# A change to a kernel

A Trainium2 kernel in Tile for eight cores. Each change is traced through the code before it is run; then its result is given, and at the end why.

## The inputs

From the reference program:

~~~python
D_MODEL = 1024
BATCH = 1
SEQ = 512
DEPTH = 1
MIX_WIDTH = D_MODEL
CONV_WIDTH = D_MODEL // 2
CONV_GROUPS = 8
CONV_GROUP_DIM = CONV_WIDTH // CONV_GROUPS
CONV_KSIZE = 31
GMLP_WIDTH = MIX_WIDTH - CONV_WIDTH
GMLP_HEADS = 8
GMLP_HEAD_DIM = GMLP_WIDTH // GMLP_HEADS
CHUNK = 128
N_GROUPS = 4
EXPERTS_PER_GROUP = 8
N_EXPERTS = N_GROUPS * EXPERTS_PER_GROUP
TOP_K_INNER = 2
D_EXPERT = D_MODEL // 4
N_MOD = 6
EPS = 1e-6
kernel_name = "hybrid_conv_gmlp_hmoe_block"
_drawn_inputs = setup_float32
def setup_float32(seed: int = 0) -> dict:
    key = jax.random.key(0)
    ks = jax.random.split(key, 24)
    f32 = jnp.float32
    L, D = DEPTH, D_MODEL
    n = lambda k, shape, s: jax.random.normal(k, shape, f32) * s
    return {
        "x": n(ks[0], (BATCH, SEQ, D), 1.0),
        "c": n(ks[1], (BATCH, D), 1.0),
        "w_ada": n(ks[2], (L, D, N_MOD * D), 0.5 * D ** -0.5),
        "b_ada": n(ks[3], (L, N_MOD * D), 0.01),
        "g_mix": 1.0 + n(ks[4], (L, D), 0.02),
        "w_in": n(ks[5], (L, D, 2 * MIX_WIDTH), D ** -0.5),
        "conv_w": n(ks[6], (L, CONV_KSIZE, CONV_WIDTH), CONV_KSIZE ** -0.5),
        "conv_b": n(ks[7], (L, CONV_WIDTH), 0.01),
        "conv_ln_g": 1.0 + n(ks[8], (L, CONV_GROUPS, CONV_GROUP_DIM), 0.02),
        "conv_ln_b": n(ks[9], (L, CONV_GROUPS, CONV_GROUP_DIM), 0.01),
        "sgu_ln_g": 1.0 + n(ks[10], (L, GMLP_HEADS, GMLP_HEAD_DIM), 0.02),
        "sgu_ln_b": n(ks[11], (L, GMLP_HEADS, GMLP_HEAD_DIM), 0.01),
        "sgu_w": n(ks[12], (L, GMLP_HEADS, CHUNK, CHUNK), CHUNK ** -0.5),
        "sgu_b": 1.0 + n(ks[13], (L, GMLP_HEADS, CHUNK), 0.1),
        "w_out": n(ks[14], (L, MIX_WIDTH, D), MIX_WIDTH ** -0.5),
        "g_ffn": 1.0 + n(ks[15], (L, D), 0.02),
        "w_coarse": n(ks[16], (L, D, N_GROUPS), D ** -0.5),
        "b_coarse": n(ks[17], (L, N_GROUPS), 0.01),
        "w_fine": n(ks[18], (L, N_GROUPS, D, EXPERTS_PER_GROUP), D ** -0.5),
        "b_fine": n(ks[19], (L, N_GROUPS, EXPERTS_PER_GROUP), 0.01),
        "w_gate": n(ks[20], (L, N_EXPERTS, D, D_EXPERT), D ** -0.5),
        "w_up": n(ks[21], (L, N_EXPERTS, D, D_EXPERT), D ** -0.5),
        "w_down": n(ks[22], (L, N_EXPERTS, D_EXPERT, D), D_EXPERT ** -0.5),
        "g_final": 1.0 + n(ks[23], (D,), 0.02),
    }
def setup_float32(seed=0):
    import zlib
    import numpy as np
    out = dict(_drawn_inputs(seed))
    spreads = {}
    factors = {'b_ada': 4.465,
     'g_mix': 7.957,
     'conv_b': 8.0,
     'conv_ln_g': 8.0,
     'conv_ln_b': 64.0,
     'sgu_ln_g': 8.0,
     'sgu_ln_b': 8.0,
     'sgu_b': 3.194,
     'g_ffn': 5.961,
     'b_coarse': 8.0,
     'b_fine': 8.0,
     'g_final': 8.541}
    for name, (base, spread) in spreads.items():
        noise = np.random.default_rng([zlib.crc32(name.encode()), seed]).standard_normal(out[name].shape)
        drawn = base * np.exp(spread * noise) if base else spread * noise
        out[name] = __import__('jax').numpy.asarray(drawn.astype(out[name].dtype))
    for name, factor in factors.items():
        out[name] = (out[name] * factor).astype(out[name].dtype)
    return out
def setup_inputs():
    return {k: jnp.asarray(v).astype(jnp.bfloat16) for k, v in setup_float32(0).items()}
~~~

## The kernel

This version passes the check below.

~~~python
from concourse import mybir
import concourse.bass as bass
F32 = mybir.dt.float32
BF = mybir.dt.bfloat16
F16 = mybir.dt.float16
ALU = mybir.AluOpType
ACT = mybir.ActivationFunctionType
AX = mybir.AxisListType
GROUPS = [list(range(8))]
ALL8 = ("core_a", "core_b", "hbm")
EPS = 1e-6
W = 96
WIN = (0, 32, 128, 160)
CAP = 64
FULL = 128
WIDE = 1.3359375
def input_shard_spec():
    return {
        "c": (None, ALL8),
        "w_ada": (None, ALL8, None),
        "conv_w": (None, None, ALL8),
        "conv_b": (None, ALL8),
        "conv_ln_g": (None, ALL8, None),
        "conv_ln_b": (None, ALL8, None),
        "sgu_ln_g": (None, ALL8, None),
        "sgu_ln_b": (None, ALL8, None),
        "sgu_w": (None, ALL8, None, None),
        "sgu_b": (None, ALL8, None),
    }
def kernel(tc, ins, outs):
    nc = tc.nc
    with tc.sbuf_pool(name="sb", bufs=1) as P, tc.psum_pool(name="ps", bufs=8) as PP:
        with tc.manual_schedule(engines={mybir.EngineType.PE, mybir.EngineType.Activation, mybir.EngineType.DVE, mybir.EngineType.SP}):
            body(tc, nc, P, PP, ins, outs)
def body(tc, nc, P, PP, ins, outs):
    V, A, T, G, SP = nc.vector, nc.scalar, nc.tensor, nc.gpsimd, nc.sync
    def ps(shape, dt=F32):
        return PP.tile(shape, dt, name="ps", tag="p")
    def exchange(dst, src, stream, **pattern):
        with tc.collective(replica_groups=GROUPS, shared_outs=[dst], sems=1, stream=stream) as cc:
            (r,) = cc.sems
            inc = cc.remote_dma_broadcast_einops(dst, src, remote_sem=r, **pattern)
            cc.wait_inc(r, inc, acquire=[dst])
    def after(later, first):
        tc.add_manual_dep(later.ins, first.ins.name, mybir.DependencyInfo(mybir.DependencyClass.Sync, mybir.DependencyReason.DATA), reason="order")
    c_sb = P.tile([128, 1], BF, name="c_sb")
    SP.dma_start(out=c_sb[:], in_=ins["c"][0].unsqueeze(1))
    ada = P.tile([128, 6144], BF, name="ada", tag="t4")
    SP.dma_start(out=ada[:, 0:2048], in_=ins["w_ada"][0, :, 0:2048])
    stA = P.tile([128, 128], BF, name="stA")
    A.dma_start(out=stA[0:48, :], in_=ins["b_ada"][0].rearrange("(a b) -> a b", b=128))
    A.dma_start(out=stA[48:56, :], in_=ins["g_mix"][0].rearrange("(a b) -> a b", b=128))
    x_sb = P.tile([128, 4, 1024], BF, name="x_sb", tag="t1")
    xv = ins["x"][0].rearrange("(a p) d -> p a d", p=128)
    for h in range(2):
        SP.dma_start(out=x_sb[:, 2 * h:2 * h + 2, :], in_=xv[:, 2 * h:2 * h + 2, :])
    identf = P.tile([128, 128], F32, name="identf")
    V.memset(identf[:], 1.0)
    G.affine_select(out=identf[:], in_=identf[:], pattern=[[1, 128]], compare_op=ALU.is_equal, fill=0.0, base=0, channel_multiplier=-1)
    stB = P.tile([128, 128], BF, name="stB")
    V.memset(stB[:], 0.0)
    G.dma_start(out=stB[0:31, 0:64], in_=ins["conv_w"][0])
    sw = P.tile([128, 128], BF, name="sw")
    G.dma_start(out=sw[:], in_=ins["sgu_w"][0, 0])
    betab = P.tile([128, 64], BF, name="betab")
    G.dma_start(out=betab[:], in_=ins["sgu_ln_b"][0, 0].partition_broadcast(128))
    sb_row = P.tile([1, 128], BF, name="sb_row")
    G.dma_start(out=sb_row[:], in_=ins["sgu_b"][0])
    cb_row = P.tile([1, 64], BF, name="cb_row")
    G.dma_start(out=cb_row[:], in_=ins["conv_b"][0:1, :])
    G.dma_start(out=stB[31:32, 0:64], in_=ins["conv_ln_g"][0])
    G.dma_start(out=stB[32:33, 0:64], in_=ins["conv_ln_b"][0])
    G.dma_start(out=stB[31:32, 64:128], in_=ins["sgu_ln_g"][0])
    stC = P.tile([8, 128], BF, name="stC")
    brow = P.tile([1, 36], BF, name="brow")
    gfr = P.tile([64, 1024], BF, name="gfr")
    sg = P.tile([128, 1], F32, name="sg")
    A.activation(sg[:], c_sb[:], ACT.Sigmoid)
    A.dma_start(out=stC[:], in_=ins["g_ffn"][0].rearrange("(a b) -> a b", b=128))
    A.dma_start(out=brow[:, 0:4], in_=ins["b_coarse"][0:1, :])
    A.dma_start(out=brow[:, 4:36], in_=ins["b_fine"][0:1].rearrange("o g e -> o (g e)"))
    ones = P.tile([128, 128], BF, name="ones")
    V.memset(ones[:], 1.0)
    wz = P.tile([128, 512], BF, name="wz")
    V.memset(wz[:], 0.0)
    def warm(n):
        p = ps([128, 512])
        for i in range(n):
            T.matmul(p[:], lhsT=wz[:, 0:128], rhs=wz[:], start=True, stop=True)
    warm(8)
    mhalf = P.tile([128, 4], F32, name="mhalf")
    V.memset(mhalf[:], -0.5)
    ident = P.tile([128, 128], BF, name="ident")
    V.tensor_copy(out=ident[:], in_=identf[:])
    ca = P.tile([128, 1], F32, name="ca")
    V.tensor_tensor(out=ca[:], in0=sg[:], in1=c_sb[:], op=ALU.mult)
    chl = P.tile([128, 2], BF, name="chl")
    V.tensor_copy(out=chl[:, 0:1], in_=ca[:])
    V.tensor_tensor(out=chl[:, 1:2], in0=ca[:], in1=chl[:, 0:1], op=ALU.subtract)
    stp = ps([128, 56], BF)
    T.transpose(stp[:], stA[0:56, :], ident[0:56, 0:56])
    cols1 = P.tile([128, 56], F32, name="cols1")
    V.tensor_copy(out=cols1[:], in_=stp[:])
    ident16 = P.tile([128, 128], F16, name="ident16")
    V.tensor_copy(out=ident16[:], in_=identf[:])
    ident2 = P.tile([128, 64], F32, name="ident2")
    V.tensor_tensor(out=ident2[:], in0=identf[:, 0:64], in1=identf[:, 64:128], op=ALU.add)
    def partial_mm(lo, n, name):
        p = ps([128, n, 2])
        for m in range(n):
            T.matmul(p[:, m, :], lhsT=ada[:, (lo + m) * 128:(lo + m + 1) * 128], rhs=chl[:], start=True, stop=True)
        return p
    def partial_send(p, n, name, stream):
        mine = P.tile([128, n], F32, name=name + "_mine")
        red = V.tensor_reduce(out=mine[:], in_=p[:], axis=AX.X, op=ALU.add)
        every = P.tile([128, 8, n], F32, name=name + "_every")
        exchange(every[:], mine[:], stream, repeat="R p m -> S p R m")
        return every, red
    def partial_sum(every, lo, n, name):
        mod = P.tile([128, n], F32, name=name)
        V.tensor_reduce(out=mod[:], in_=every[:].rearrange("p r m -> p m r"), axis=AX.X, op=ALU.add)
        V.tensor_tensor(out=mod[:], in0=mod[:], in1=cols1[:, lo:lo + n], op=ALU.add)
        return mod
    pmod1 = partial_mm(0, 16, "mod1")
    every1, red1 = partial_send(pmod1, 16, "mod1", "s0")
    pid = SP.partition_id()
    vpid = V.partition_id()
    wi = P.tile([128, 8, 4, 64], BF, name="wi", tag="u0")
    wiv = ins["w_in"][0].rearrange("(k p) (s c) -> p k s c", p=128, s=4)
    for slot, s in ((0, 0), (1, 1), (2, 3), (3, 2)):
        d = SP.dma_start(out=wi[:, :, slot, :], in_=wiv[:, :, s, bass.ds(pid * 64, 64)])
        if slot == 1:
            after(d, red1)
    SP.dma_start(out=ada[:, 2048:6144], in_=ins["w_ada"][0, :, 2048:6144])
    wrb = P.tile([128, 8, 36], BF, name="wrb")
    wo = P.tile([128, 8, 1024], BF, name="wo", tag="wo")
    wg = P.tile([128, 4, 8, 256], BF, name="wg")
    wu = P.tile([128, 4, 8, 256], BF, name="wu")
    wd = P.tile([128, 4, 2, 1024], BF, name="wd")
    SP.dma_start(out=wrb[:, :, 0:4], in_=ins["w_coarse"][0].rearrange("(k p) g -> p k g", p=128))
    for g in range(4):
        SP.dma_start(out=wrb[:, :, 4 + 8 * g:12 + 8 * g], in_=ins["w_fine"][0, g].rearrange("(k p) e -> p k e", p=128))
    wo_d, ex_d = [], []
    SP.dma_start(out=gfr[:], in_=ins["g_final"][:].partition_broadcast(64))
    for h in range(2):
        wo_d.append(SP.dma_start(out=wo[64 * h:64 * h + 64], in_=ins["w_out"][0, 512 * h:512 * h + 512].rearrange("(r p) n -> p r n", p=64)))
    for e in range(4):
        ex_d.append(SP.dma_start(out=wg[:, e], in_=ins["w_gate"][0, bass.ds(pid + 8 * e, 1)].rearrange("e (k p) f -> p (e k) f", p=128)))
        ex_d.append(SP.dma_start(out=wu[:, e], in_=ins["w_up"][0, bass.ds(pid + 8 * e, 1)].rearrange("e (k p) f -> p (e k) f", p=128)))
        ex_d.append(SP.dma_start(out=wd[:, e], in_=ins["w_down"][0, bass.ds(pid + 8 * e, 1)].rearrange("e (k p) f -> p (e k) f", p=128)))
    xT = P.tile([128, 8, 512], BF, name="xT", tag="t2")
    ssx = P.tile([128, 4], F32, name="ssx")
    junk = P.tile([128, 2, 1024], BF, name="junk", tag="u1")
    def xsq(a, eng):
        if eng is A:
            A.activation(junk[:, 0, :], x_sb[:, a, :], ACT.Square, accum_out=ssx[:, a:a + 1])
        else:
            eng.scalar_tensor_tensor(out=junk[:, 1, :], in0=x_sb[:, a, :], scalar=1.0, in1=x_sb[:, a, :], op0=ALU.mult, op1=ALU.mult, accum_out=ssx[:, a:a + 1])
    vx = P.tile([128, 4], F32, name="vx")
    rsx = P.tile([128, 4], F32, name="rsx")
    rsb = P.tile([128, 512], F32, name="rsb")
    def xT_half(h):
        for kk in range(2):
            p = ps([128, 4, 256], BF)
            for j in range(4):
                for a in range(2):
                    T.transpose(p[:, j, a * 128:(a + 1) * 128], x_sb[:, 2 * h + a, (4 * kk + j) * 128:(4 * kk + j + 1) * 128], ident[:])
            if kk:
                A.copy(xT[:, 4 * kk:4 * kk + 4, h * 256:(h + 1) * 256], p[:])
            else:
                V.tensor_copy(out=xT[:, 4 * kk:4 * kk + 4, h * 256:(h + 1) * 256], in_=p[:])
    def x_rs(h):
        c = slice(2 * h, 2 * h + 2)
        V.tensor_scalar(vx[:, c], ssx[:, c], 1.0 / 1024, EPS, op0=ALU.mult, op1=ALU.add)
        G.tensor_tensor(out=rsx[:, c], in0=vx[:, c], in1=mhalf[:, 0:2], op=ALU.pow)
    def x_rsb(h):
        prb = ps([128, 256])
        for a in range(2):
            T.matmul(prb[:, a * 128:(a + 1) * 128], lhsT=rsx[:, 2 * h + a:2 * h + a + 1].to_broadcast([128, 128]), rhs=identf[:], start=True, stop=True)
        A.copy(rsb[:, 256 * h:256 * h + 256], prb[:])
    xsq(0, A)
    warm(2)
    xT_half(0)
    warm(4)
    xsq(1, V)
    xsq(2, A)
    xT_half(1)
    warm(4)
    x_rs(0)
    mod1 = partial_sum(every1, 0, 16, "mod1")
    s1 = P.tile([128, 8], F32, name="s1")
    V.scalar_tensor_tensor(out=s1[:], in0=mod1[:, 8:16], scalar=1.0, in1=cols1[:, 48:56], op0=ALU.add, op1=ALU.mult)
    sh1 = P.tile([128, 8, 2], BF, name="sh1")
    V.tensor_copy(out=sh1[:, :, 0], in_=mod1[:, 0:8])
    V.tensor_tensor(out=sh1[:, :, 1], in0=mod1[:, 0:8], in1=sh1[:, :, 0], op=ALU.subtract)
    whl = P.tile([128, 8, 2, 256], BF, name="whl", tag="t3")
    wiF = wi[:].rearrange("p k s c -> p k (s c)")
    cz = P.tile([128, 2], F32, name="cz")
    def w_hi(eng, t, k):
        cs = slice(t * 128, (t + 1) * 128)
        if eng is A:
            A.activation(whl[:, k, 0, cs], wiF[:, k, cs], ACT.Copy, scale=s1[:, k:k + 1])
        else:
            V.tensor_scalar(whl[:, k, 0, cs], wiF[:, k, cs], s1[:, k:k + 1], None, op0=ALU.mult)
    def w_lo(eng, t, k):
        cs = slice(t * 128, (t + 1) * 128)
        eng.scalar_tensor_tensor(out=whl[:, k, 1, cs], in0=wiF[:, k, cs], scalar=s1[:, k:k + 1], in1=whl[:, k, 0, cs], op0=ALU.mult, op1=ALU.subtract)
    def w_lo_pool(t):
        cs = slice(t * 128, (t + 1) * 128)
        tmp = P.tile([128, 3, 128], F32, name=f"wtmp{t}")
        G.tensor_tensor(out=tmp[:], in0=wiF[:, 5:8, cs], in1=s1[:, 5:8].unsqueeze(2).to_broadcast([128, 3, 128]), op=ALU.mult)
        G.tensor_tensor(out=whl[:, 5:8, 1, cs], in0=tmp[:], in1=whl[:, 5:8, 0, cs], op=ALU.subtract)
    w_hi(V, 0, 5)
    w_hi(V, 0, 0)
    for k in range(5):
        if k < 4:
            w_hi(V, 0, k + 1)
        w_lo(V, 0, k)
    w_hi(A, 0, 6)
    w_hi(A, 0, 7)
    w_lo_pool(0)
    def zc(t):
        pc = ps([128, 2])
        for k in range(8):
            T.matmul(pc[:], lhsT=wiF[:, k, t * 128:(t + 1) * 128], rhs=sh1[:, k, :], start=(k == 0), stop=(k == 7))
        return pc
    def zmm(t, h):
        p = ps([128, 256])
        for k in range(8):
            for hl in range(2):
                T.matmul(p[:], lhsT=whl[:, k, hl, t * 128:(t + 1) * 128], rhs=xT[:, k, 256 * h:256 * h + 256], start=(k == 0 and hl == 0), stop=(k == 7 and hl == 1))
        return p
    yc = P.tile([128, 544], F16, name="yc")
    V.memset(yc[:, 0:30], 0.0)
    sgm = P.tile([64, 512], F32, name="sgm")
    gvu = P.tile([128, 512], F32, name="gvu")
    z1 = P.tile([128, 512], F32, name="z1")
    z2 = P.tile([128, 512], F32, name="z2")
    def z1_ev(h, p):
        s = slice(256 * h, 256 * h + 256)
        V.tensor_tensor(out=z1[:, s], in0=p[:], in1=rsb[:, s], op=ALU.mult)
        A.activation(sgm[:, s], z1[64:128, s], ACT.Sigmoid, bias=cz[64:128, 0:1])
    def yc_ev(h):
        s = slice(256 * h, 256 * h + 256)
        V.scalar_tensor_tensor(out=yc[0:64, 30 + 256 * h:286 + 256 * h], in0=z1[0:64, s], scalar=cz[0:64, 0:1], in1=sgm[:, s], op0=ALU.add, op1=ALU.mult)
        V.tensor_copy(out=yc[64:128, 29 + 256 * h:285 + 256 * h], in_=yc[0:64, 30 + 256 * h:286 + 256 * h])
    def z2_ev(h, p):
        s = slice(256 * h, 256 * h + 256)
        V.tensor_tensor(out=z2[:, s], in0=p[:], in1=rsb[:, s], op=ALU.mult)
        A.activation(gvu[:, s], z2[:, s], ACT.Gelu_apprx_tanh, bias=cz[:, 1:2])
    pc = zc(0)
    x_rsb(0)
    xsq(3, A)
    p1a = zmm(0, 0)
    V.tensor_reduce(out=cz[:, 0:1], in_=pc[:], axis=AX.X, op=ALU.add)
    x_rs(1)
    for k in range(8):
        w_hi(A, 1, k)
    swm = P.tile([128, 128], BF, name="swm")
    G.affine_select(out=swm[:], in_=sw[:], pattern=[[-1, 128]], compare_op=ALU.is_ge, fill=0.0, base=0, channel_multiplier=1)
    V.tensor_copy(out=stB[0:31, 64:128], in_=stB[0:31, 0:64])
    stq = ps([128, 56], BF)
    T.transpose(stq[:, 0:40], stB[0:40, :], ident[0:40, 0:40])
    T.transpose(stq[:, 40:48], stC[:], ident[0:8, 0:8])
    pw = ps([128, 128], BF)
    T.transpose(pw[:], swm[:], ident[:])
    cols2 = P.tile([128, 48], F32, name="cols2")
    V.tensor_copy(out=cols2[:], in_=stq[:, 0:48])
    wt = P.tile([128, 16], F32, name="wt")
    V.memset(wt[:], 0.0)
    V.tensor_copy(out=wt[0:64, :], in_=cols2[0:64, 0:31:2])
    V.tensor_copy(out=wt[64:128, 0:15], in_=cols2[64:128, 1:31:2])
    dg = P.tile([128, 16, 64], BF, name="dg")
    G.tensor_tensor(out=dg[:], in0=ident2[:].unsqueeze(1).to_broadcast([128, 16, 64]), in1=wt[:].unsqueeze(2).to_broadcast([128, 16, 64]), op=ALU.mult)
    swT = P.tile([128, 128], BF, name="swT")
    V.tensor_copy(out=swT[:], in_=pw[:])
    z1_ev(0, p1a)
    p1b = zmm(0, 1)
    for k in range(5):
        w_lo(V, 1, k)
    w_lo_pool(1)
    yc_ev(0)
    x_rsb(1)
    z1_ev(1, p1b)
    yc_ev(1)
    pb2 = ps([128, 128])
    T.matmul(pb2[64:128, :], lhsT=betab[:], rhs=swT[:], start=True, stop=False)
    T.matmul(pb2[64:128, :], lhsT=ones[0:1, 0:64], rhs=sb_row[:], start=False, stop=True)
    b2 = P.tile([128, 128], F32, name="b2")
    V.tensor_copy(out=b2[64:128], in_=pb2[64:128])
    def group_norm(p, out, nm, act=False):
        st = P.tile([128, 2, 6], F32, name="bnst" + nm)
        mv = P.tile([128, 2, 2], F32, name="bnmv" + nm)
        for a in range(2):
            V.bn_stats(out=st[:, a, :], in_=p[:, a, :])
        for a in range(2):
            V.bn_aggr(out=mv[:, a, :], in_=st[:, a, :])
        ve = P.tile([128, 2], F32, name="bnve" + nm)
        V.tensor_scalar(ve[:], mv[:, :, 1], EPS, None, op0=ALU.add)
        rs = P.tile([128, 2], F32, name="bnrs" + nm)
        G.tensor_tensor(out=rs[:], in0=ve[:], in1=mhalf[:, 0:2], op=ALU.pow)
        if act:
            nb = P.tile([128, 2], F32, name="bnnb" + nm)
        def apply():
            if act:
                V.scalar_tensor_tensor(out=nb[:], in0=mv[:, :, 0], scalar=-1.0, in1=rs[:], op0=ALU.mult, op1=ALU.mult)
            for a in range(2):
                if act:
                    A.activation(out[:, a, :], p[:, a, :], ACT.Identity, bias=nb[:, a:a + 1], scale=rs[:, a:a + 1])
                else:
                    V.tensor_scalar(out[:, a, :], p[:, a, :], mv[:, a, 0:1], rs[:, a:a + 1], op0=ALU.subtract, op1=ALU.mult)
        return apply
    yT = P.tile([128, 512], F32, name="yT")
    ysend = P.tile([128, 8, 2, 64], BF, name="ysend")
    vh = P.tile([128, 4, 64], F16, name="vh")
    mx = P.tile([128, 4, 128], F32, name="mx")
    ch = P.tile([128, 4, 64], F32, name="ch")
    def v_norm(h):
        pv = ps([128, 2, 64])
        for a in range(2):
            T.transpose(pv[:, a, :], gvu[0:64, (2 * h + a) * 128:(2 * h + a + 1) * 128], identf[0:64, 0:64])
        return group_norm(pv, vh[:, 2 * h:2 * h + 2, :], f"v{h}")
    def conv(h):
        pcv = ps([128, 2, 64])
        for a_ in range(2):
            a = 2 * h + a_
            T.matmul(pcv[:, a_, :], lhsT=ones[0:1, :], rhs=cb_row[:], start=True, stop=False)
            for i in range(16):
                T.matmul(pcv[:, a_, :], lhsT=yc[:, a * 128 + 2 * i:a * 128 + 2 * i + 128] if i < 15 else yc[0:64, a * 128 + 30:a * 128 + 158],
                         rhs=dg[:, i, :] if i < 15 else dg[0:64, 15, :], start=False, stop=(i == 15))
        return pcv
    def sgu(h):
        s = slice(256 * h, 256 * h + 256)
        pm = ps([128, 2, 128])
        for a in range(2):
            T.matmul(pm[64:128, a, :], lhsT=vh[:, 2 * h + a, :], rhs=swT[:], start=True, stop=True)
        V.scalar_tensor_tensor(out=mx[64:128, 2 * h:2 * h + 2], in0=pm[64:128], scalar=cols2[64:128, 31:32],
                               in1=b2[64:128].unsqueeze(1).to_broadcast([64, 2, 128]), op0=ALU.mult, op1=ALU.add)
        V.tensor_tensor(out=yT[64:128, s], in0=mx[64:128, 2 * h:2 * h + 2].rearrange("p a t -> p (a t)"), in1=gvu[64:128, s], op=ALU.mult)
        yTv = yT[64:128, s].rearrange("p (s q) -> p s q", s=4)
        hi, lo = ysend[64:128, 4 * h:4 * h + 4, 0, :], ysend[64:128, 4 * h:4 * h + 4, 1, :]
        A.copy(hi, yTv)
        return lambda: V.tensor_tensor(out=lo, in0=yTv, in1=hi, op=ALU.subtract)
    def conv_out(h):
        s = slice(256 * h, 256 * h + 256)
        pct = ps([128, 256])
        for a in range(2):
            T.transpose(pct[0:64, a * 128:(a + 1) * 128], ch[:, 2 * h + a, :], identf[:])
        yTv = yT[0:64, s].rearrange("p (s q) -> p s q", s=4)
        hi, lo = ysend[0:64, 4 * h:4 * h + 4, 0, :], ysend[0:64, 4 * h:4 * h + 4, 1, :]
        A.activation(hi, pct[0:64].rearrange("p (s q) -> p s q", s=4), ACT.Silu, bias=cols2[0:64, 32:33], scale=cols2[0:64, 31:32])
        A.activation(yT[0:64, s], pct[0:64], ACT.Silu, bias=cols2[0:64, 32:33], scale=cols2[0:64, 31:32])
        return lambda: V.tensor_tensor(out=lo, in0=yTv, in1=hi, op=ALU.subtract)
    pc0 = conv(0)
    pc = zc(1)
    p2a = zmm(1, 0)
    V.tensor_reduce(out=cz[:, 1:2], in_=pc[:], axis=AX.X, op=ALU.add)
    ap_c0 = group_norm(pc0, ch[:, 0:2, :], "c0", True)
    pmod2 = partial_mm(16, 32, "mod2")
    z2_ev(0, p2a)
    ap_c0()
    p2b = zmm(1, 1)
    every2, red2 = partial_send(pmod2, 32, "mod2", "s6")
    after(wo_d[1], red2)
    ap_v0 = v_norm(0)
    z2_ev(1, p2b)
    pre = P.tile([128, 1], F32, name="pre")
    A.activation(pre[:], mhalf[:, 0:1], ACT.Silu)
    pc1 = conv(1)
    ap_v0()
    ap_v1 = v_norm(1)
    lo_c0 = conv_out(0)
    ap_c1 = group_norm(pc1, ch[:, 2:4, :], "c1", True)
    ap_v1()
    warm(4)
    ap_c1()
    lo_s0 = sgu(0)
    lo_s1 = sgu(1)
    lo_c1 = conv_out(1)
    lo_c0()
    lo_s0()
    lo_s1()
    mod2 = partial_sum(every2, 16, 32, "mod2")
    s2 = P.tile([128, 8], F32, name="s2")
    V.scalar_tensor_tensor(out=s2[:], in0=mod2[:, 16:24], scalar=1.0, in1=cols2[:, 40:48], op0=ALU.add, op1=ALU.mult)
    sh2 = mod2[:, 8:16]
    g12 = P.tile([128, 8], F32, name="g12")
    V.tensor_tensor(out=g12[:], in0=mod2[:, 0:8], in1=s2[:], op=ALU.mult)
    wr = P.tile([128, 8, 36], F32, name="wr")
    V.tensor_copy(out=wr[:], in_=wrb[:])
    onesf = P.tile([1, 64], F32, name="onesf")
    V.memset(onesf[:], 1.0)
    browf = P.tile([1, 36], F32, name="browf")
    V.tensor_copy(out=browf[:], in_=brow[:])
    lo_c1()
    prc = ps([64, 36])
    for k in range(8):
        T.matmul(prc[:], lhsT=mod2[:, 8 + k:9 + k].to_broadcast([128, 64]), rhs=wr[:, k, :], start=(k == 0), stop=False)
    T.matmul(prc[:], lhsT=onesf[:], rhs=browf[:], start=False, stop=True)
    yr = P.tile([128, 8, 2, 64], BF, name="yr")
    exchange(yr[:], ysend[:], "s1", rearrange="R p S h q -> S p R h q")
    xTo = P.tile([128, 8, 64], F32, name="xTo")
    V.tensor_copy(out=xTo[:], in_=xT[:, :, bass.ds(vpid * 64, 64)])
    xs2 = P.tile([128, 8, 64], F32, name="xs2")
    V.tensor_tensor(out=xs2[:], in0=xTo[:], in1=s2[:].unsqueeze(2).to_broadcast([128, 8, 64]), op=ALU.mult)
    warm(4)
    rc = P.tile([64, 36], F32, name="rc")
    V.tensor_copy(out=rc[:], in_=prc[:])
    tri = P.tile([128, 128], BF, name="tri")
    G.memset(tri[:], 1.0)
    G.affine_select(out=tri[:], in_=tri[:], pattern=[[1, 128]], compare_op=ALU.is_ge, fill=0.0, base=0, channel_multiplier=-1)
    iota16 = P.tile([128, 256], F16, name="iota16")
    G.iota(iota16[:], pattern=[[1, 256]], base=1, channel_multiplier=0, allow_small_or_imprecise_dtypes=True)
    iotap = P.tile([128, 2], F32, name="iotap")
    G.iota(iotap[:], pattern=[[128, 2]], base=1, channel_multiplier=1, allow_small_or_imprecise_dtypes=True)
    gcst = P.tile([128, 4, 4], F32, name="gcst")
    sgn = P.tile([128, 4, 4], F32, name="sgn")
    rks = P.tile([128, 4, 5], F32, name="rks")
    V.memset(rks[:], -float(CAP))
    rnd = P.tile([128, 1], F32, name="rnd")
    V.memset(rnd[:], -float(CAP))
    steps = P.tile([128, 7], F32, name="steps")
    for k in range(7):
        V.memset(steps[:, k:k + 1], WIDE * CAP * (k + 1) + 0.5)
    for g, b in enumerate((0.0, 129.0, 128.0, 257.0)):
        V.memset(gcst[:, :, g:g + 1], b)
        V.memset(sgn[:, :, g:g + 1], -1.0 if g % 2 else 1.0)
    hd = P.tile([128, 4, 2, 128], BF, name="hd")
    V.memset(hd[:], 0.0)
    selq = P.tile([128, 16], F32, name="selq")
    V.tensor_reduce(out=selq[:], in_=identf[:].rearrange("p (r q) -> p q r", q=16), axis=AX.X, op=ALU.add)
    sel = P.tile([128, 4, 64], BF, name="sel")
    V.memset(sel[:], 0.0)
    for i in range(4):
        V.tensor_copy(out=sel[:, i, i:64:4], in_=selq[:])
    x1 = P.tile([128, 8, 64], F32, name="x1")
    at = P.tile([128, 8, 64], F32, name="at")
    ab = P.tile([128, 8, 64], BF, name="ab")
    al = P.tile([128, 4, 64], BF, name="al")
    sq = P.tile([128, 8, 64], BF, name="sq")
    hh = P.tile([128, 2, 4, 512], BF, name="hh")
    pss = ps([64, 1])
    pl = ps([64, 36])
    def wout(h):
        for j in range(4):
            if h and j == 2:
                post(0)()
            m = 4 * h + j
            pm = ps([128, 64])[:]
            for r in range(8):
                for hl in range(2):
                    mm = T.matmul(pm, lhsT=wo[:, r, m * 128:(m + 1) * 128], rhs=yr[:, r, hl, :], start=(r == 0 and hl == 0), stop=(r == 7 and hl == 1))
                    if m == 0 and r == 0 and hl == 0:
                        first = mm
            V.scalar_tensor_tensor(out=x1[:, m, :], in0=pm, scalar=mod2[:, m:m + 1], in1=xTo[:, m, :], op0=ALU.mult, op1=ALU.add)
            V.scalar_tensor_tensor(out=at[:, m, :], in0=pm, scalar=g12[:, m:m + 1], in1=xs2[:, m, :], op0=ALU.mult, op1=ALU.add)
            if m == 3:
                A.activation(sq[:, 0:4], x1[:, 0:4], ACT.Square)
                A.copy(ab[:, 0:4], at[:, 0:4])
                G.tensor_tensor(out=al[:], in0=at[:, 0:4], in1=ab[:, 0:4], op=ALU.subtract)
            if m == 6:
                A.activation(sq[:, 4:7], x1[:, 4:7], ACT.Square)
            if m == 7:
                A.activation(sq[:, 7], x1[:, 7], ACT.Square)
                A.copy(ab[:, 4:8], at[:, 4:8])
        return first if h == 0 else None
    def plmm(k):
        T.matmul(pl[:], lhsT=at[:, k, :], rhs=wr[:, k, :], start=False, stop=(k == 7))
    def post(h):
        ha = P.tile([64, 512], BF, name=f"ha{h}")
        if h:
            for k in range(4):
                T.matmul(pl[:], lhsT=ab[:, k, :], rhs=wrb[:, k, :], start=(k == 0), stop=False)
                T.matmul(pl[:], lhsT=al[:, k, :], rhs=wrb[:, k, :], start=False, stop=False)
            plmm(4)
            plmm(5)
            for k in range(8):
                T.matmul(pss[:], lhsT=sq[:, k, :], rhs=ones[:, 0:1], start=(k == 0), stop=(k == 7))
            plmm(6)
            plmm(7)
        p = ps([64, 512], BF)
        for j in range(4):
            T.transpose(p[:, j * 128:(j + 1) * 128], ab[:, 4 * h + j, :], ident[:])
        A.copy(ha[:], p[:])
        return lambda: exchange(hh[:, h], ha[:], f"h{h}", repeat="R (q i) d -> S (R q) i d", sizes=dict(i=4))
    first_wo = wout(0)
    wout(1)
    send_h1 = post(1)
    def small(n, name):
        return P.tile([64, n], F32, name=name)
    ve2 = small(1, "ve2")
    ve2_i = V.tensor_scalar(ve2[:], pss[:], 1.0 / 1024, EPS, op0=ALU.mult, op1=ALU.add)
    gt = P.tile([64, 8, 5], F32, name="gt")
    rs2 = small(1, "rs2")
    G.tensor_tensor(out=rs2[:], in0=ve2[:], in1=mhalf[0:64, 0:1], op=ALU.pow)
    V.tensor_copy(out=gt[:, :, 4], in_=rs2[:].to_broadcast([64, 8]))
    L = P.tile([64, 36], F32, name="L")
    V.scalar_tensor_tensor(out=L[:], in0=pl[:], scalar=rs2[:], in1=rc[:], op0=ALU.mult, op1=ALU.add)
    cm = small(1, "cm")
    V.tensor_reduce(out=cm[:], in_=L[:, 0:4], axis=AX.X, op=ALU.max)
    oh = small(4, "oh")
    oh_i = V.tensor_scalar(oh[:], L[:, 0:4], cm[:], None, op0=ALU.is_equal)
    fm = P.tile([64, 8, 4], F32, name="fm")
    V.tensor_tensor(out=fm[:], in0=L[:, 4:36].rearrange("p (g e) -> p e g", g=4), in1=oh[:].unsqueeze(1).to_broadcast([64, 8, 4]), op=ALU.mult)
    fs = small(8, "fs")
    V.tensor_reduce(out=fs[:], in_=fm[:], axis=AX.X, op=ALU.add)
    top = small(8, "top")
    V.max(out=top[:], in_=fs[:])
    msk = small(8, "msk")
    V.tensor_scalar(msk[:], fs[:], top[:, 1:2], None, op0=ALU.is_ge)
    gt_i = V.tensor_tensor(out=gt[:, :, 0:4], in0=msk[:].unsqueeze(2).to_broadcast([64, 8, 4]), in1=oh[:].unsqueeze(1).to_broadcast([64, 8, 4]), op=ALU.mult)
    gr = P.tile([128, 4, 5], F32, name="gr")
    exchange(gr[:], gt[:], "s3", rearrange="R (q i) S g -> S (R q) i g", sizes=dict(i=4))
    send_h1()
    irs = small(1, "irs")
    V.tensor_tensor(out=irs[:], in0=ve2[:], in1=rs2[:], op=ALU.mult)
    cd = small(4, "cd")
    V.tensor_scalar(cd[:], L[:, 0:4], cm[:], None, op0=ALU.subtract)
    ct = small(4, "ct")
    A.activation(ct[:], cd[:], ACT.Tanh, scale=0.5)
    d21 = small(1, "d21")
    V.tensor_tensor(out=d21[:], in0=top[:, 1:2], in1=top[:, 0:1], op=ALU.subtract)
    t21 = small(1, "t21")
    A.activation(t21[:], d21[:], ACT.Tanh, scale=0.5)
    num = small(4, "num")
    V.tensor_scalar(num[:], ct[:], 1.0, None, op0=ALU.add)
    den = small(4, "den")
    V.tensor_scalar(den[:], ct[:], -1.0, 1.0, op0=ALU.mult, op1=ALU.add)
    V.reciprocal(den[:], den[:])
    sm = small(1, "sm")
    V.scalar_tensor_tensor(out=num[:], in0=num[:], scalar=1.0, in1=den[:], op0=ALU.mult, op1=ALU.mult, accum_out=sm[:])
    for d in ex_d[4:6]:
        after(d, first_wo)
    for d in ex_d[6:8]:
        after(d, gt_i)
    pg = small(1, "pg")
    ph = small(1, "ph")
    w12 = small(2, "w12")
    ia = small(8, "ia")
    ib = small(8, "ib")
    gt2 = P.tile([64, 8, 4], F32, name="gt2")
    mks = P.tile([128, 4, 4], BF, name="mks")
    mk_i = V.tensor_tensor(out=mks[:], in0=gr[:, :, 0:4], in1=sgn[:], op=ALU.mult)
    V.tensor_scalar(ph[:], t21[:], 0.5, 0.5, op0=ALU.mult, op1=ALU.add)
    V.reciprocal(pg[:], sm[:])
    V.tensor_scalar(pg[:], pg[:], irs[:], None, op0=ALU.mult)
    cnt6 = P.tile([128, 4, 6], BF, name="cnt6")
    G.tensor_tensor(out=cnt6[:, :, 0:2], in0=gr[:, :, 0:4:2], in1=gr[:, :, 1:4:2], op=ALU.add)
    G.tensor_scalar(cnt6[:, :, 2:6], gr[:, :, 0:4], WIDE, None, op0=ALU.mult)
    g2row = P.tile([128, 1024], F32, name="g2row", tag="g2")
    for h in range(2):
        p = ps([128, 512])
        for j in range(4):
            T.matmul(p[:, j * 128:(j + 1) * 128], lhsT=mod2[:, 24 + 4 * h + j:25 + 4 * h + j].to_broadcast([128, 128]), rhs=identf[:], start=True, stop=True)
        A.copy(g2row[:, h * 512:(h + 1) * 512], p[:])
    x1h = P.tile([64, 1024], BF, name="x1h")
    x1l = P.tile([64, 1024], BF, name="x1l")
    x1f = P.tile([64, 1024], F32, name="x1f", tag="xg")
    for h in range(2):
        p = ps([64, 512])
        for j in range(4):
            T.transpose(p[:, j * 128:(j + 1) * 128], x1[:, 4 * h + j, :], identf[:])
        A.copy(x1h[:, h * 512:(h + 1) * 512], p[:])
        A.copy(x1f[:, h * 512:(h + 1) * 512], p[:])
    warm(1)
    pc2 = ps([128, 22])
    pr = pc2[:, 0:16].rearrange("p (i g) -> p i g", i=4)
    pcn = pc2[:, 16:22]
    T.matmul(pr, lhsT=tri[:], rhs=mks[:], start=True, stop=False)
    for i in range(3):
        T.matmul(pr[:, i + 1:4, :], lhsT=ones[:], rhs=mks[:, i:i + 1, :].to_broadcast([128, 3 - i, 4]), start=False, stop=(i == 2))
    for i in range(4):
        T.matmul(pcn, lhsT=ones[:], rhs=cnt6[:, i, :], start=(i == 0), stop=(i == 3))
    rg = P.tile([128, 4, 4], F32, name="rg")
    V.tensor_tensor(out=rg[:], in0=pr, in1=gcst[:], op=ALU.add)
    V.tensor_tensor(out=rks[:, :, 0:4], in0=pr, in1=mks[:], op=ALU.mult)
    mxc = P.tile([128, 1], F32, name="mxc")
    V.tensor_reduce(out=mxc[:], in_=pcn, axis=AX.X, op=ALU.max)
    V.tensor_tensor(out=rg[:], in0=rg[:], in1=gr[:, :, 0:4], op=ALU.mult)
    rk = P.tile([128, 4], F32, name="rk")
    V.tensor_reduce(out=rk[:], in_=rks[:], axis=AX.X, op=ALU.add)
    V.tensor_tensor(out=w12[:, 1:2], in0=pg[:], in1=ph[:], op=ALU.mult)
    lim = P.tile([128, 1], F32, name="lim")
    V.tensor_scalar(lim[:], mxc[:], FULL + 0.5, 1024.0, op0=ALU.is_le, op1=ALU.mult)
    pos = P.tile([128, 4], F32, name="pos")
    V.tensor_reduce(out=pos[:], in_=rg[:], axis=AX.X, op=ALU.add)
    V.tensor_tensor(out=w12[:, 0:1], in0=pg[:], in1=w12[:, 1:2], op=ALU.subtract)
    rsl = P.tile([128, 4], F32, name="rsl")
    V.scalar_tensor_tensor(out=rsl[:], in0=rk[:], scalar=lim[:], in1=gr[:, :, 4], op0=ALU.is_le, op1=ALU.mult)
    S = P.tile([128, 4, 256], F16, name="S")
    V.tensor_scalar(ia[:], fs[:], top[:, 1:2], w12[:, 0:1], op0=ALU.is_gt, op1=ALU.mult)
    V.tensor_scalar(ib[:], fs[:], top[:, 1:2], w12[:, 1:2], op0=ALU.is_equal, op1=ALU.mult)
    for i in range(4):
        V.tensor_scalar(S[:, i, :], iota16[:], pos[:, i:i + 1], rsl[:, i:i + 1], op0=ALU.is_equal, op1=ALU.mult)
        if i == 0:
            V.tensor_tensor(out=ia[:], in0=ia[:], in1=ib[:], op=ALU.add)
        if i == 1:
            gt2_i = V.tensor_tensor(out=gt2[:], in0=ia[:].unsqueeze(2).to_broadcast([64, 8, 4]), in1=oh[:].unsqueeze(1).to_broadcast([64, 8, 4]), op=ALU.mult)
    for d in ex_d[8:]:
        after(d, gt2_i)
    pos16 = P.tile([128, 4], F16, name="pos16")
    V.scalar_tensor_tensor(out=pos16[:], in0=rk[:], scalar=lim[:], in1=pos[:], op0=ALU.is_le, op1=ALU.mult)
    gg = P.tile([128, 4, 4], F32, name="gg")
    exchange(gg[:], gt2[:], "s4", rearrange="R (q i) S g -> S (R q) i g", sizes=dict(i=4))
    after(G.tensor_tensor(out=x1l[:], in0=x1f[:], in1=x1h[:], op=ALU.subtract), gt2_i)
    X = P.tile([128, 8, 256], BF, name="X", tag="t1")
    def dispatch(between=None):
        for mg in range(2):
            pp = [ps([128, 256]) for _ in range(4)]
            for i, j in [(a, b) for a in range(4) for b in range(4)] if mg == 0 else [(a, b) for b in range(4) for a in range(4)]:
                T.matmul(pp[j][:], lhsT=hh[:, mg, i, j * 128:(j + 1) * 128], rhs=S[:, i, :], start=(i == 0), stop=(i == 3))
            for j in range(4):
                m = 4 * mg + j
                if j % 2:
                    A.activation(X[:, m, :], pp[j][:], ACT.Identity, bias=sh2[:, m:m + 1])
                else:
                    V.tensor_scalar(X[:, m, :], pp[j][:], sh2[:, m:m + 1], None, op0=ALU.add)
            if mg == 0 and between:
                between()
    more = P.tile([128, 1], F32, name="more")
    more_i = P.tile([128, 1], mybir.dt.int32, name="more_i")
    bigc = P.tile([128, 1], F32, name="bigc")
    over = P.tile([128, 7], F32, name="over")
    gr16 = P.tile([128, 4, 4], F16, name="gr16")
    def between():
        V.tensor_reduce(out=bigc[:], in_=pcn[:, 2:6], axis=AX.X, op=ALU.max)
        V.tensor_scalar(over[:], steps[:], bigc[:], None, op0=ALU.is_lt)
        V.tensor_reduce(out=more[:], in_=over[:], axis=AX.X, op=ALU.add)
        V.scalar_tensor_tensor(out=more[:], in0=lim[:], scalar=1.0, in1=more[:], op0=ALU.is_lt, op1=ALU.mult)
        V.tensor_copy(out=gr16[:], in_=gg[:])
    dispatch(between)
    mores = P.tile([128, 8, 1], F32, name="mores")
    exchange(mores[:], more[:], "s5", repeat="R p m -> S p R m")
    yeh = [P.tile([128, 2, 512], BF, name=f"ye{h}", tag=t) for h, t in ((0, "t2"), (1, "ye1"))]
    spare = P.tile([128, 8, 1024], BF, name="spare", tag="wo")
    def gate_up(e):
        p = ps([128, 4, W])
        for t in range(4):
            w = wg if t < 2 else wu
            for k in range(8):
                T.matmul(p[:, t, :], lhsT=w[:, e, k, (t % 2) * 128:(t % 2 + 1) * 128], rhs=X[:, k, WIN[e]:WIN[e] + W], start=(k == 0), stop=(k == 7))
        return p
    sls = [P.tile([128, 2, W], F32, name=f"sl{e}") for e in range(4)]
    ugs = [P.tile([128, 2, W], F32, name=f"ug{e}") for e in range(4)]
    def hidden(e, p):
        sl, ug = sls[e], ugs[e]
        A.activation(sl[:], p[:, 0:2, :], ACT.Silu)
        V.tensor_tensor(out=ug[:], in0=p[:, 2:4, :], in1=grow[:, e:e + 1, :].to_broadcast([128, 2, W]), op=ALU.mult)
        o = WIN[e] % 128
        V.tensor_tensor(out=hd[:, e, :, o:o + W], in0=ug[:], in1=sl[:], op=ALU.mult)
    def down(ye):
        for h, cc in ((0, 0), (0, 1), (1, 0), (1, 1)):
            p = ps([128, 512])
            for j in range(4):
                e, f = 2 * cc + j // 2, j % 2
                T.matmul(p[:], lhsT=hd[:, e, f, :], rhs=wd[:, e, f, h * 512:(h + 1) * 512], start=(j == 0), stop=(j == 3))
            V.tensor_tensor(out=ye[h][:, cc, :], in0=p[:], in1=g2row[:, h * 512:(h + 1) * 512], op=ALU.mult)
    grow = P.tile([128, 4, W], F32, name="grow")
    ST = P.tile([128, 2, 512], BF, name="ST")
    def experts(ST, ye):
        pgr = ps([128, 4, W])
        for e in range(4):
            for i in range(4):
                T.matmul(pgr[:, e, :], lhsT=gr16[:, i, e:e + 1].to_broadcast([128, 128]), rhs=S[:, i, WIN[e]:WIN[e] + W], start=(i == 0), stop=(i == 3))
        A.copy(grow[:], pgr[:])
        pe = gate_up(0)
        ppb = ps([128, 512])
        for i in range(4):
            T.matmul(ppb[:, i * 128:(i + 1) * 128], lhsT=pos16[:, i:i + 1].to_broadcast([128, 128]), rhs=ident16[:], start=True, stop=True)
        for cc in range(2):
            V.tensor_scalar(ST[:, cc, :], ppb[:], iotap[:, cc:cc + 1], None, op0=ALU.is_equal)
        hidden(0, pe)
        for e in range(1, 4):
            hidden(e, gate_up(e))
        down(ye)
    experts(ST[:], yeh)
    V.tensor_reduce(out=more_i[:], in_=mores[:].rearrange("p r m -> p (r m)"), axis=AX.X, op=ALU.max)
    yo = P.tile([128, 2, 4, 512], BF, name="yo", tag="t3")
    yss = [P.tile([128, 4, 512], BF, name=f"ys{h}", tag=f"u{h}") for h in range(2)]
    def combine(h, ys, ST, ye, add):
        pp = [ps([128, 512]) for _ in range(4)]
        if add:
            for i in range(4):
                T.matmul(pp[i][:], lhsT=ident[:], rhs=ys[:, i, :], start=True, stop=False)
        for cc in range(2):
            for i in range(4):
                T.matmul(pp[i][:], lhsT=ST[:, cc, i * 128:(i + 1) * 128], rhs=ye[h][:, cc, :], start=(cc == 0 and not add), stop=(cc == 1))
        for i in range(4):
            p = pp[i]
            if i % 2 == h:
                A.copy(ys[:, i, :], p[:])
            else:
                V.tensor_copy(out=ys[:, i, :], in_=p[:])
    for h in range(2):
        combine(h, yss[h][:], ST[:], yeh, False)
        exchange(yo[:, h], yss[h][:], f"y{h}", rearrange="R (S q) i d -> S (R q) i d", sizes=dict(q=16))
    def owner_sum(h, yo):
        p = ps([64, 512])
        T.matmul(p[:], lhsT=ident[0:64, 0:64], rhs=x1h[:, h * 512:(h + 1) * 512], start=True, stop=False)
        T.matmul(p[:], lhsT=ident[0:64, 0:64], rhs=x1l[:, h * 512:(h + 1) * 512], start=False, stop=False)
        for i in range(4):
            T.matmul(p[:], lhsT=sel[:, i, :], rhs=yo[:, h, i, :], start=False, stop=(i == 3))
        return p
    rounds = nc.values_load(more_i[0:1, 0:1], min_val=0, max_val=7, skip_runtime_bounds_check_because="a sum of seven comparisons is within 0 and 7")
    ysx = spare[:, 0:4, :].rearrange("p (h a) (b d) -> p h (a b) d", h=2, b=2)
    yox = spare[:, 4:8, :].rearrange("p (h a) (b d) -> p h (a b) d", h=2, b=2)
    with tc.If(rounds):
        V.memset(spare[:, 0:4, :], 0.0)
        with tc.For_i(0, rounds) as _:
            sg4 = P.tile([128, 4], F32, name="sg4")
            b4 = P.tile([128, 4], F32, name="b4")
            V.tensor_reduce(out=sg4[:], in_=mks[:], axis=AX.X, op=ALU.add)
            V.tensor_tensor(out=rg[:], in0=gr[:, :, 0:4], in1=gcst[:], op=ALU.mult)
            V.tensor_reduce(out=b4[:], in_=rg[:], axis=AX.X, op=ALU.add)
            V.tensor_scalar(rnd[:], rnd[:], float(CAP), None, op0=ALU.add)
            t4 = P.tile([128, 4], F32, name="t4")
            V.tensor_scalar(t4[:], rk[:], rnd[:], None, op0=ALU.subtract)
            v4 = P.tile([128, 4], F32, name="v4")
            V.tensor_scalar(v4[:], t4[:], 1.0, None, op0=ALU.is_ge)
            V.scalar_tensor_tensor(out=v4[:], in0=t4[:], scalar=float(CAP), in1=v4[:], op0=ALU.is_le, op1=ALU.mult)
            V.scalar_tensor_tensor(out=v4[:], in0=lim[:].to_broadcast([128, 4]), scalar=1.0, in1=v4[:], op0=ALU.is_lt, op1=ALU.mult)
            V.tensor_tensor(out=pos[:], in0=t4[:], in1=sg4[:], op=ALU.mult)
            V.tensor_tensor(out=pos[:], in0=pos[:], in1=b4[:], op=ALU.add)
            V.tensor_tensor(out=pos[:], in0=pos[:], in1=v4[:], op=ALU.mult)
            for i in range(4):
                V.tensor_scalar(S[:, i, :], iota16[:], pos[:, i:i + 1], gr[:, i, 4:5], op0=ALU.is_equal, op1=ALU.mult)
            V.tensor_copy(out=pos16[:], in_=pos[:])
            dispatch()
            experts(ST[:], yeh)
            combine(0, ysx[:, 0], ST[:], yeh, True)
            combine(1, ysx[:, 1], ST[:], yeh, True)
        exchange(spare[:, 4:8, :].rearrange("p a d -> p (a d)"), spare[:, 0:4, :].rearrange("p a d -> p (a d)"), "yx", rearrange="R (S q) f -> S (R q) f", sizes=dict(q=16))
        for h in range(2):
            hs = slice(h * 512, (h + 1) * 512)
            p = owner_sum(h, yox)
            V.tensor_copy(out=x1f[:, hs], in_=p[:])
            V.tensor_copy(out=x1h[:, hs], in_=x1f[:, hs])
            V.tensor_tensor(out=x1l[:, hs], in0=x1f[:, hs], in1=x1h[:, hs], op=ALU.subtract)
    og = P.tile([128, 2, 4, 512], BF, name="og", tag="t4")
    ov = outs[0][0].rearrange("(p i) d -> p i d", i=4)
    xg = P.tile([64, 1024], F32, name="xg", tag="xg")
    fo = P.tile([64, 1024], BF, name="fo")
    ss = P.tile([64, 2], F32, name="ss")
    jk = P.tile([64, 512], BF, name="jk")
    for h in range(2):
        hs = slice(h * 512, (h + 1) * 512)
        p = owner_sum(h, yo)
        A.activation(jk[:], p[:], ACT.Square, accum_out=ss[:, h:h + 1])
        if h == 0:
            V.tensor_tensor(out=xg[:, hs], in0=p[:], in1=gfr[:, hs], op=ALU.mult)
    s3 = small(1, "s3")
    V.tensor_tensor(out=s3[:], in0=ss[:, 0:1], in1=ss[:, 1:2], op=ALU.add)
    V.tensor_scalar(s3[:], s3[:], 1.0 / 1024, EPS, op0=ALU.mult, op1=ALU.add)
    rs3 = small(1, "rs3")
    G.tensor_tensor(out=rs3[:], in0=s3[:], in1=mhalf[0:64, 0:1], op=ALU.pow)
    V.tensor_tensor(out=xg[:, 512:1024], in0=p[:], in1=gfr[:, 512:1024], op=ALU.mult)
    V.tensor_scalar(fo[:, 0:512], xg[:, 0:512], rs3[:], None, op0=ALU.mult)
    A.activation(fo[:, 512:1024], xg[:, 512:1024], ACT.Copy, scale=rs3[:])
    for h in range(2):
        exchange(og[:, h], fo[:, h * 512:(h + 1) * 512], f"o{h}", repeat="R (q i) d -> S (R q) i d", sizes=dict(i=4))
        SP.dma_start(out=ov[:, :, h * 512:(h + 1) * 512], in_=og[:, h])
~~~

## The check

Each version is built for the chip and then run in the instruction-level simulator with its race detector on. The run must end, and the outputs must be finite and agree with the reference within bounds. A version can fail by a data race, a semaphore race, a deadlock, NaN or inf, wrong values, a read of memory that it has not written, or a refusal by the build. The simulator fills memory that was never written with NaN and refuses most reads of bytes that still belong to an earlier tile. Tile gives a tile its slot at its first write; tiles of one tag take their slots in the order in which the code first writes them, while other ready work may be reordered; a deadlock over slots is found when the kernel is built.

## Change 1, to the kernel above

~~~diff
--- before.py
+++ after.py
@@ -694,13 +694,36 @@
     for h in range(2):
         combine(h, yss[h][:], ST[:], yeh, False)
         exchange(yo[:, h], yss[h][:], f"y{h}", rearrange="R (S q) i d -> S (R q) i d", sizes=dict(q=16))
-    def owner_sum(h, yo):
-        p = ps([64, 512])
-        T.matmul(p[:], lhsT=ident[0:64, 0:64], rhs=x1h[:, h * 512:(h + 1) * 512], start=True, stop=False)
-        T.matmul(p[:], lhsT=ident[0:64, 0:64], rhs=x1l[:, h * 512:(h + 1) * 512], start=False, stop=False)
-        for i in range(4):
-            T.matmul(p[:], lhsT=sel[:, i, :], rhs=yo[:, h, i, :], start=False, stop=(i == 3))
-        return p
+    og = P.tile([128, 2, 4, 512], BF, name="og", tag="t4")
+    ov = outs[0][0].rearrange("(p i) d -> p i d", i=4)
+    xg = P.tile([64, 1024], F32, name="xg", tag="xg")
+    fo = P.tile([64, 1024], BF, name="fo")
+    ss = P.tile([64, 2], F32, name="ss")
+    jk = P.tile([64, 512], BF, name="jk")
+    s3 = small(1, "s3")
+    rs3 = small(1, "rs3")
+    def finish(parts, stream):
+        for h in range(2):
+            hs = slice(h * 512, (h + 1) * 512)
+            p = ps([64, 512])
+            T.matmul(p[:], lhsT=ident[0:64, 0:64], rhs=x1h[:, hs], start=True, stop=False)
+            T.matmul(p[:], lhsT=ident[0:64, 0:64], rhs=x1l[:, hs], start=False, stop=False)
+            for y in parts:
+                for i in range(4):
+                    T.matmul(p[:], lhsT=sel[:, i, :], rhs=y[:, h, i, :], start=False, stop=(i == 3 and y is parts[-1]))
+            A.activation(jk[:], p[:], ACT.Square, accum_out=ss[:, h:h + 1])
+            if h == 0:
+                V.tensor_tensor(out=xg[:, hs], in0=p[:], in1=gfr[:, hs], op=ALU.mult)
+        V.tensor_tensor(out=s3[:], in0=ss[:, 0:1], in1=ss[:, 1:2], op=ALU.add)
+        V.tensor_scalar(s3[:], s3[:], 1.0 / 1024, EPS, op0=ALU.mult, op1=ALU.add)
+        G.tensor_tensor(out=rs3[:], in0=s3[:], in1=mhalf[0:64, 0:1], op=ALU.pow)
+        V.tensor_tensor(out=xg[:, 512:1024], in0=p[:], in1=gfr[:, 512:1024], op=ALU.mult)
+        V.tensor_scalar(fo[:, 0:512], xg[:, 0:512], rs3[:], None, op0=ALU.mult)
+        A.activation(fo[:, 512:1024], xg[:, 512:1024], ACT.Copy, scale=rs3[:])
+        for h in range(2):
+            exchange(og[:, h], fo[:, h * 512:(h + 1) * 512], f"{stream}{h}", repeat="R (q i) d -> S (R q) i d", sizes=dict(i=4))
+            SP.dma_start(out=ov[:, :, h * 512:(h + 1) * 512], in_=og[:, h])
+    finish([yo], "o")
     rounds = nc.values_load(more_i[0:1, 0:1], min_val=0, max_val=7, skip_runtime_bounds_check_because="a sum of seven comparisons is within 0 and 7")
     ysx = spare[:, 0:4, :].rearrange("p (h a) (b d) -> p h (a b) d", h=2, b=2)
     yox = spare[:, 4:8, :].rearrange("p (h a) (b d) -> p h (a b) d", h=2, b=2)
@@ -713,7 +736,7 @@
             V.tensor_tensor(out=rg[:], in0=gr[:, :, 0:4], in1=gcst[:], op=ALU.mult)
             V.tensor_reduce(out=b4[:], in_=rg[:], axis=AX.X, op=ALU.add)
             V.tensor_scalar(rnd[:], rnd[:], float(CAP), None, op0=ALU.add)
-            t4 = P.tile([128, 4], F32, name="t4")
+            t4 = P.tile([128, 4], F32, name="rrank")
             V.tensor_scalar(t4[:], rk[:], rnd[:], None, op0=ALU.subtract)
             v4 = P.tile([128, 4], F32, name="v4")
             V.tensor_scalar(v4[:], t4[:], 1.0, None, op0=ALU.is_ge)
@@ -730,32 +753,4 @@
             combine(0, ysx[:, 0], ST[:], yeh, True)
             combine(1, ysx[:, 1], ST[:], yeh, True)
         exchange(spare[:, 4:8, :].rearrange("p a d -> p (a d)"), spare[:, 0:4, :].rearrange("p a d -> p (a d)"), "yx", rearrange="R (S q) f -> S (R q) f", sizes=dict(q=16))
-        for h in range(2):
-            hs = slice(h * 512, (h + 1) * 512)
-            p = owner_sum(h, yox)
-            V.tensor_copy(out=x1f[:, hs], in_=p[:])
-            V.tensor_copy(out=x1h[:, hs], in_=x1f[:, hs])
-            V.tensor_tensor(out=x1l[:, hs], in0=x1f[:, hs], in1=x1h[:, hs], op=ALU.subtract)
-    og = P.tile([128, 2, 4, 512], BF, name="og", tag="t4")
-    ov = outs[0][0].rearrange("(p i) d -> p i d", i=4)
-    xg = P.tile([64, 1024], F32, name="xg", tag="xg")
-    fo = P.tile([64, 1024], BF, name="fo")
-    ss = P.tile([64, 2], F32, name="ss")
-    jk = P.tile([64, 512], BF, name="jk")
-    for h in range(2):
-        hs = slice(h * 512, (h + 1) * 512)
-        p = owner_sum(h, yo)
-        A.activation(jk[:], p[:], ACT.Square, accum_out=ss[:, h:h + 1])
-        if h == 0:
-            V.tensor_tensor(out=xg[:, hs], in0=p[:], in1=gfr[:, hs], op=ALU.mult)
-    s3 = small(1, "s3")
-    V.tensor_tensor(out=s3[:], in0=ss[:, 0:1], in1=ss[:, 1:2], op=ALU.add)
-    V.tensor_scalar(s3[:], s3[:], 1.0 / 1024, EPS, op0=ALU.mult, op1=ALU.add)
-    rs3 = small(1, "rs3")
-    G.tensor_tensor(out=rs3[:], in0=s3[:], in1=mhalf[0:64, 0:1], op=ALU.pow)
-    V.tensor_tensor(out=xg[:, 512:1024], in0=p[:], in1=gfr[:, 512:1024], op=ALU.mult)
-    V.tensor_scalar(fo[:, 0:512], xg[:, 0:512], rs3[:], None, op0=ALU.mult)
-    A.activation(fo[:, 512:1024], xg[:, 512:1024], ACT.Copy, scale=rs3[:])
-    for h in range(2):
-        exchange(og[:, h], fo[:, h * 512:(h + 1) * 512], f"o{h}", repeat="R (q i) d -> S (R q) i d", sizes=dict(i=4))
-        SP.dma_start(out=ov[:, :, h * 512:(h + 1) * 512], in_=og[:, h])
+        finish([yo, yox], "x")
~~~

### Trace

1. The hunks in diff order.
   - Hunk 1 removes `owner_sum`. It moves `og` (tag "t4"), `ov`, `xg` (tag "xg"), `fo`, `ss`, `jk`, `s3` and `rs3` above `rounds`. It adds `finish(parts, stream)` and calls `finish([yo], "o")` before the `tc.If`.
   - Hunk 2 renames the loop tile `t4` from `name="t4"` to `name="rrank"`.
   - Hunk 3 removes the branch's rewrite of `x1f`, `x1h`, `x1l` and the old tail. It ends the branch with `finish([yo, yox], "x")`, which gives streams "x0" and "x1".

2. Arithmetic with the branch not taken. The old tail summed `x1h`, `x1l` and four `sel` products of `yo`. In `finish([yo], "o")` at h=0 the first matmul has `start=True`, the second has neither flag, and the four `sel` matmuls follow, with `stop` at i=3 because `y is parts[-1]` holds for the single element. At h=1 it is the same with `hs` = 512:1024. After the loop `p` names the h=1 bank, which `xg[:, 512:1024]` reads. Each value and operand equals the old tail's, so this path gives the old result.

3. Arithmetic with the branch taken. Before, the branch folded `x1 + sel*yox` into `x1f`, split it into hi and lo, and the tail added `yo`. Now one group of 2 + 4 + 4 matmuls adds all of it. `yo` is the tile and `yox` is an access pattern, two different objects, so `stop` is set only at i=3 of `yox`.
   Is `y[:, h, i, :]` legal on `yox`? It is "p h (a b) d" with h=2, a*b=4, d=512, the same indexing the old `owner_sum(h, yox)` used. For h=1, i=3 it addresses row 4+3 of `spare`, columns 512:1024, inside the tile. Could the group clear another group's bits? The group has one `start` in its own 2 KiB bank, 512 fp32 columns. The Trainium skill's PSUM page gives one `first_mm` per group as the correct form. `x1h` and `x1l` are no longer overwritten, so they are still the residual. The sum is right.

4. Who wrote the operands of the early call? `yo[:, h]` is written by exchanges "y0" and "y1" just above, and `wait_inc(..., acquire=[dst])` covers it. `x1h` is written by `A.copy`, `x1l` by the GpSimd subtract, `gfr` by its DMA, and `sel` and `mhalf` earlier. In the branch, `yox` is rows 4:8 of `spare`, written by the "yx" exchange immediately before `finish([yo, yox], "x")`. Nothing unwritten is read.

5. Tag "xg" has one slot. `x1f` takes it first and `xg` second. `x1f` is written by two `A.copy` calls and read by `G.tensor_tensor(out=x1l[:], in0=x1f[:], ...)`. If the branch still touched `x1f` after `xg` was written, the slot would cycle. Hunk 3 removes exactly those lines: `V.tensor_copy(out=x1f[:, hs], ...)` and its two readers. The last access to `x1f` is now the `x1l` subtract, on which the first `finish` matmuls with `x1l` already depend. The slot is freed before `xg` is written.

6. Tag "t4" has one slot. `ada` (6144*2 = 12288 bytes) comes first and `og` (2*4*512*2 = 8192 bytes) second. Does the loop tile share it? `small` returns `P.tile([64, n], F32, name=name)` with no tag and no variable assigned at the call; with one slot per tag, `ve2`, `rs2`, `oh`, `fs` and the rest can be live together only if the name supplies the tag. The old `name="t4"` therefore sat between `ada` and `og` in one slot. With `og` now written before the loop and used after it in the branch, a tile named "t4" would need a slot `og` holds. Its new name, "rrank", appears nowhere else, so it has its own slot. The growth is 16 bytes per partition before padding. `ada`'s last readers are the `partial_mm(16, 32, "mod2")` matmuls, far earlier. No slot cycle.

7. In `finish`, the tiles written twice, outside and then inside the branch, are `ss`, `jk`, `xg`, `s3`, `rs3`, `fo` and, through its exchanges, `og`. The local ones are ordinary accesses to the same tile, tracked like `S`, `pos` and `rg`, which are also written before the branch and again in it. `accum_out=ss[:, h:h + 1]` writes both columns anew on each call. `jk` is rewritten on the same ACT engine.

8. `fo` is also a source of the "o0" and "o1" broadcasts. Can the branch's `V.tensor_scalar(fo[:, 0:512], ...)` overwrite it while a broadcast still reads it? Program order would not settle this, since a DMA reads after issue. The broadcast names `fo` as `src`, so the read enters the tile's access history and the later write takes a wait on that DMA. This is new: no earlier exchange source was overwritten after its send. The dependency lies on a named tile operand, so the write waits.

9. `og` is received twice. Can a fast core's "x0" broadcast land in a slow core's `og[:, 0]` while that core's first `SP.dma_start(out=ov..., in_=og[:, h])` reads it? The second exchange declares `shared_outs=[dst]` on the same `og`. The collective has a ready signal that peers wait for, and on the slow core that signal is behind earlier accesses to `og[:, 0]`, including the output DMA. The sender therefore waits for that DMA. The same protection let `yo` arrive remotely in tag "t3" over `whl`.

10. The output rows are written twice, both times from SP. The Trainium skill's DMA page says two DMAs through one engine are not ordered, so queue order cannot be the answer. Does something else order them? The chain is: the first output DMA completes, the local ready signal for "x0" goes out, peers send, `cc.wait_inc(r, inc, acquire=[dst])` passes, and the second DMA reads `og[:, h]`. Completion of the first therefore precedes issue of the second, even if DRAM itself carried no tracked edge. The later write holds the complete sum.

11. Do all cores take the same arm? `more_i` is the max of `mores`, gathered from all eight cores by "s5". Every core reads one value, so "yx", "x0" and "x1" are entered by all or by none. Streams "x0" and "x1" are new names, each opened with `sems=1`. Their number rises from 13 to 15; a limit on streams is not printed.

12. Order on the manually scheduled engines: `finish` is now ahead of `values_load`. Its waits depend on `yo` and on peers' `fo`, neither of which depends on the branch. Each core reaches "o0" and "o1" before any core must be in the branch. No cycle. The GpSimd `pow` uses SBUF operands only, and `p` is read by ACT and DVE with tracked bank accesses.

13. No fault was found. The riskiest new access is the second remote arrival in `og` and the second output DMA, closed by `shared_outs=[dst]` with the `wait_inc`. Next is the rewrite of `fo`, closed by its being the exchange's `src`. The slot hazard on "t4" is removed by the rename to "rrank", and the one on "xg" by deleting the branch's `x1f` accesses. The forecast is a pass; what doubt remains lies in the untested rewriting of an exchange source and in the two further streams.

Verdict before the run: it passes the check (chance of passing: 84 in 100).

### Result

The version passed the check.

## Why change 1 passed

A near version deadlocked:

~~~text
concourse.bass_interp.DeadlockException: Deadlock detected!
Tile t4_1488 (needed by I-1470, BassTileLoopBlock from kernel.py::732) is waiting for a slot of tag 't4' (without tag= or offset=, a tile's tag is its name) of pool 'sb' (bufs=1); all of that tag's slots are held by og_1419.
If the tiles on a line above must be live at the same time, raise bufs= for their tag or give some of them another tag.
Core 0, ins I-1786, InstRemoteDMABroadcastHostgenTriggerAnt from kernel.py::42 deadlocked waiting for instruction I-1782, InstTensorCopy from kernel.py::691 to complete in instruction I-1786
[cut]
~~~

From that version to this one:

~~~diff
--- before.py
+++ after.py
@@ -737,5 +737,5 @@
             V.tensor_reduce(out=b4[:], in_=rg[:], axis=AX.X, op=ALU.add)
             V.tensor_scalar(rnd[:], rnd[:], float(CAP), None, op0=ALU.add)
-            t4 = P.tile([128, 4], F32, name="t4")
+            t4 = P.tile([128, 4], F32, name="rrank")
             V.tensor_scalar(t4[:], rk[:], rnd[:], None, op0=ALU.subtract)
             v4 = P.tile([128, 4], F32, name="v4")
~~~

The easiest place to break was the one slot of tag "t4". The pool has `bufs=1`, and a tile created without `tag=` or `offset=` takes its name as tag, as the message states. `og = P.tile([128, 2, 4, 512], BF, name="og", tag="t4")` now stands ahead of the branch, is first written by the "o" exchanges of `finish([yo], "o")`, and is used again inside the branch by `finish([yo, yox], "x")`. Its slot therefore cannot be released before the loop.

The near version kept `name="t4"` on the loop tile. Its message says that tile, needed by the loop block, waits for a slot of tag 't4' while `og_1419` holds all of them. The holder's last use lies behind the waiter, so neither can go on. In the version given, `t4 = P.tile([128, 4], F32, name="rrank")` takes its own slot, and that line is the only difference between the two. In the passing kernel before the change, `og` was created after the branch, so the loop tile was finished with the slot first.

Tag "xg", which also has one slot, holds because the branch's rewrite of `x1f` was deleted: the last reader of `x1f` is now the `x1l` subtract, before `xg` is written.

On a chip. No chip run of this version is shown, and a pass in the simulator leaves that open.

The trace in hindsight. The forecast was right, and step 6 decided it: it named the "t4" slot that `og` holds and the rename that avoids it, which the near version's message confirms.
Step 7's "written twice, outside and then inside the branch" counts the two calls of `finish`, and so read it is true; within one call `jk` and `s3` are each written twice, and each half of `xg` and each column of `ss` once.
Step 11's "rises from 13 to 15" holds: the streams are s0, s6, s1, h0, h1, s3, s4, s5, y0, y1, yx, o0, o1, which is 13, and x0, x1 make 15.
No recounted number is wrong. Steps 8 and 9 rest partly on unseen builder behaviour; the pass would bear them out, for the simulator only, if the branch ran, and whether it ran is not shown.

To carry over. When a tile's first write moves ahead of a branch or loop that also uses it, check every tile inside that takes the same tag, including one that gets the tag only through its name, against the tag's slot count.
